# RMSNorm, gated convolution and dilated local attention, output projection, residual

A Trainium2 kernel in Tile, and a series of changes to it. Each change is traced through the code, then its result is given.

Phase A normalises and transposes `x`, multiplies it by `w_in` in split halves, and stores the transposed activations, q/k, v and gate rows to DRAM tensors. Phase B runs attention unit by unit: `qk`, `logits` and `exps` make probabilities, which are split into a high and a low fp16 half and transposed (in either order), the transpose either on TensorE (`by_pe`) or by a DMA out of an `SRC` buffer, and multiplied with V in `av`. In between, `fill` advances `conv_gen`, which runs the convolution matmuls chunk by chunk out of `hb` tiles through PSUM banks 0 to 2. At the end the attention groups are joined, gated, projected with `w_out` and added to `x`. Pool tiles share slots by tag, and the framework derives all waits from the accesses to each tile in code order.

## The inputs

The reference program's inputs, by name, type and shape:

~~~text
x: float32 [1, 4096, 1024]
norm_w: float32 [1024]
w_in: float32 [1024, 4096]
conv_w: float32 [3, 512]
conv_b: float32 [512]
q_norm_w: float32 [64]
k_norm_w: float32 [64]
rel_bias: float32 [32, 8]
w_out: float32 [1024, 1024]
~~~

## The kernel

This version passes the check below. Parts that the changes do not touch are left out, as marked.

~~~python
import math
from contextlib import ExitStack
import concourse.bass as bass
import concourse.tile as tile
from concourse import mybir
from concourse._compat import with_exitstack
import concourse._compat as _compat
def _warn_once_fixed(msg, *args, **kwargs):
    kwargs.pop("level", None)
_compat.warn_once_per_call_stack = _warn_once_fixed
_compat.log.warn_once_per_call_stack = _warn_once_fixed
F32 = mybir.dt.float32
F32R = mybir.dt.float32r
F16 = mybir.dt.float16
I32 = mybir.dt.int32
U16 = mybir.dt.uint16
AF = mybir.ActivationFunctionType
OP = mybir.AluOpType
AX = mybir.AxisListType
PSUM = bass.MemoryType.PSUM
DRAM = bass.MemoryType.DRAM
S = 4096
D = 1024
WC = 4 * D
H = 8
DH = 64
KT = D // 128
NT = S // 128
DILS = (1, 4, 16)
HALF = 64
NBK = 32
EPS = 1e-6
RW = 2 * (DH + 2)
P_SCALE = 16384.0
V_SCALE = 1024.0
QK_SCALE = 1024.0
H_SCALE = 512.0
W_TOP = 32768.0
BIG = 3.0e38
VEC = 383
CJ = (0, 2, 3, 1)
PTB = 4
CHUNKS = ((0, 1024, 71, 1), (1024, 2048, 79, 1), (2048, 3072, 87, 1), (3072, 4096, 94, 2))
SRCB = 2
LB = 3
WA = 3
WB = 4
WD = 12
LAG = 3
QZB = 4
def dap(t, off, dims):
    return bass.AP(tensor=t.tensor, offset=t.offset + off, ap=[list(d) for d in dims])
@with_exitstack
# ... lines 54 to 67 left out
):
# ... lines 69 to 72 left out
    dram = ctx.enter_context(tc.tile_pool(name="dram", bufs=1, space=DRAM))
    hT_d = [dram.tile([128, 4 * KT * 128], F16, name=f"hT{c}") for c in range(16)]
    qk_d = dram.tile([S, 4, 640], F16, name="qk_d")
    v_d = dram.tile([S, H, 128], F16, name="v_d")
    sz_d = dram.tile([S, 512], F32, name="sz_d")
    y_d = dram.tile([4, 128, S], F32, name="y_d")
    o_d0 = [dram.tile([S // 4, 4, RW], F32, name=f"o_d0_{i}") for i in range(4)]
    o_d = [None] + [dram.tile([S, 4, RW], F32, name=f"o_d{g}") for g in (1, 2)]
    def o_rows(g, t):
        rows = o_d[g][t * 128:(t + 1) * 128] if g else o_d0[t // 8][t % 8 * 128:(t % 8 + 1) * 128]
        return rows.rearrange("p a e -> p (a e)")
    vec_d = dram.tile([H, 3, VEC], F32, name="vec_d")
    bv_d = dram.tile([H, 3, 128, VEC], F32, name="bv_d")
    consts = ctx.enter_context(tc.tile_pool(name="consts", bufs=1))
    wpool = ctx.enter_context(tc.tile_pool(name="wpool", bufs=1))
    stage = [None]
    def bank(n, shape, dt=F32):
        return ps.tile(shape, dt, name=f"bank{n % 8}")
    identf = consts.tile([128, 128], F32, name="identf")
    alpha = consts.tile([128, 1], F32, name="alpha")
    cvec = consts.tile([128, DH], F32, name="cvec")
    cw = consts.tile([128, 4, 4], F32, name="cw")
    wsc = consts.tile([128, 8], F32, name="wsc")
    inv = consts.tile([128, 8], F32, name="inv")
    cz = consts.tile([128, 2], F32, name="cz")
    hb = {}
    def h_room(c, n):
        hb[c] = wpool.tile([128, 2, 2, KT, 128], F16, name=f"hb{n}")
        return hb[c]
    def split(hi, lo, src, hi_eng, lo_eng):
        if len(hi.shape) == 3 and len(src.shape) == 2:
            src = src.rearrange("p (a b) -> p a b", a=hi.shape[1])
        if hi_eng is nc.scalar:
            nc.scalar.activation(hi, src, AF.Copy)
        else:
            hi_eng.tensor_copy(hi, src)
        lo_eng.tensor_tensor(lo, src, hi.bitcast(F32), op=OP.subtract)
    def stage_in(src, eng=None):
        st = stage[0].tile([128, 512], F32, name="wst")
        (eng or nc.sync).dma_start(st if len(src.ap) == 2 else st.rearrange("p (a b) -> p a b", a=src.ap[1][1]), src)
        return st
    def w_tasks(pieces, ahead=3, eng=None):
        got = {}
        def dma(n):
            got[n] = stage_in(pieces[n][2], eng)
        def spl(n):
            hi, lo, _, he, le = pieces[n]
            hi, lo = (x() if callable(x) else x for x in (hi, lo))
            split(hi, lo, got.pop(n), he, le)
        tasks = [lambda n=n: dma(n) for n in range(ahead)]
        for n in range(len(pieces)):
            tasks.append(lambda n=n: spl(n))
            if n + ahead < len(pieces):
                tasks.append(lambda n=n: dma(n + ahead))
        return tasks
    def spaced(tasks, ahead, first, gap):
        out = tasks[:ahead] + [lambda: None] * first
        for task in tasks[ahead:]:
            out += [task] + [lambda: None] * gap
        return out
    def run_tasks(tasks, n=None):
        for _ in range(len(tasks) if n is None else min(n, len(tasks))):
            tasks.pop(0)()
    wo = {}
    def w_out_tile(i, part):
        n = 16 * (i // 8) + 4 * (i % 8 // 2) + 2 * (i % 2) + part
        wo[i, part] = wpool.tile([128, 512], F32R, name=f"w{n}")
        return wo[i, part]
    def w_out_pieces(g):
        pieces = []
        for i in range(8 * g, 8 * g + 8):
            kt, j = i // 2, i % 2
            src = w_out[kt * 128:(kt + 1) * 128, j * 512:(j + 1) * 512]
            pieces.append((lambda i=i: w_out_tile(i, 0), lambda i=i: w_out_tile(i, 1), src, nc.scalar, nc.gpsimd if i % 2 else nc.vector))
        return pieces
    phA = ExitStack()
    stage[0] = phA.enter_context(tc.tile_pool(name="stageA", bufs=4))
    pa = phA.enter_context(tc.tile_pool(name="pa", bufs=1))
    ps = ctx.enter_context(tc.tile_pool(name="ps", bufs=1, space=PSUM))
    wa = [pa.tile([128, 2, 512], F16, name=f"wa{n}") for n in range(32)]
    vinv = pa.tile([128, 512], F32, name="vinv")
    mhalf = pa.tile([128, H], F32, name="mhalf")
    nc.vector.memset(mhalf, -0.5)
    XT = {}
    xts = wpool.tile([128, 2, D], F32, name="hb3")
    xts = [pa.tile([128, D], F32, name="xt"), xts[:, 0], xts[:, 1]]
    def load_x(t):
        XT[t] = xts[t % 3]
        nc.sync.dma_start(XT[t], xf[t * 128:(t + 1) * 128, :])
    def w_in_piece(cg, kt):
        return w_in[kt * 128:(kt + 1) * 128, cg * 512:(cg + 1) * 512]
    raw = {}
    def load_raw(cg):
        for kt in range(KT):
            raw[cg, kt] = wpool.tile([128, 512], F32, name=f"w{(cg - 4) * 8 + kt}")
            nc.sync.dma_start(raw[cg, kt], w_in_piece(cg, kt))
    load_x(0)
    nwc = pa.tile([128, KT], F32, name="nwc")
# ... lines 171 to 177 left out
    jp = pa.tile([128, 128], I32, name="wk", bufs=3)
    nc.gpsimd.iota(jp, pattern=[[1, 128]], base=0, channel_multiplier=-1)
    nc.vector.tensor_scalar(identf, jp, 0.0, None, op0=OP.is_equal)
    ones = pa.tile([128, 128], F32, name="ones")
    nc.vector.tensor_scalar(ones, jp, 0.0, 1.0, op0=OP.mult, op1=OP.add)
    ones16 = pa.tile([128, 128], F16, name="ones16")
    nc.vector.tensor_scalar(ones16, jp, 0.0, 1.0, op0=OP.mult, op1=OP.add)
    def rsqrt1(ss, n, scale, tag):
        ms = pa.tile([128, n], F32, name="rs_m" + tag, bufs=4)
        r0 = pa.tile([128, n], F32, name="rs_r" + tag, bufs=4)
        nc.vector.tensor_scalar(ms, ss, scale, EPS, op0=OP.mult, op1=OP.add)
        nc.gpsimd.tensor_tensor(r0, ms, mhalf[:, :n], op=OP.pow)
        return ms, r0
    def rsqrt2(rs, a, b):
        ms, r0 = rs
        tt = pa.tile(ms.shape, F32, name=f"rs_t{ms.shape[1]}", bufs=2)
        nc.vector.tensor_tensor(tt, r0, r0, op=OP.mult)
        nc.vector.tensor_tensor(tt, tt, ms, op=OP.mult)
        nc.vector.tensor_scalar(tt, tt, a, b, op0=OP.mult, op1=OP.add)
        nc.vector.tensor_tensor(r0, r0, tt, op=OP.mult)
        return r0
    nws = pa.tile([128, 8, KT], F32, name="nws")
    wss = pa.tile([128, 8, KT], F32, name="wss")
    rqs = pa.tile([128, 2, 4], F32, name="rqs")
    def w_square(cg, kt, src):
        sq = pa.tile([128, D], F16, name="xsq")[:, 0:512]
        nc.scalar.activation(sq, src, AF.Square, scale=nwc[:, kt:kt + 1], accum_out=wss[:, cg, kt:kt + 1])
    def w_max(cg, kt, src):
        nc.vector.tensor_reduce(wss[:, cg, kt:kt + 1], src, axis=AX.X, op=OP.max, apply_absolute_value=True)
    def w_scale(cg, maxima=0):
# ... lines 208 to 211 left out
        tot = pa.tile([128, 2], F32, name="wtot", bufs=2)
# ... lines 213 to 231 left out
        if cg in (3, 7):
            nc.vector.tensor_scalar(cz[:, cg // 4:cg // 4 + 1], i, 0.5, None, op0=OP.mult)
    def w_split(hi, lo, src, cg, kt):
        s = nws[:, cg, kt:kt + 1]
        nc.scalar.activation(hi, src, AF.Copy, scale=s)
        nc.vector.scalar_tensor_tensor(lo, src, s, hi, op0=OP.mult, op1=OP.subtract)
    def spl(cg, kt):
        w = wa[(cg - 4) * 8 + kt]
        w_split(w[:, 0], w[:, 1], raw.pop((cg, kt)), cg, kt)
    def square(cg, n):
        w_square(cg, n, raw[cg, n])
        w_max(cg, n + 4, raw[cg, n + 4])
    wc = [[[None] * 4 for _ in range(4)] for _ in range(2)]
    def conv_w_tasks():
        tasks, got = [], {}
        todo = []
        for e, j in enumerate(CJ):
            todo += [(e, j, kt, 0) for kt in range(KT)] + [(e, j, kt, 1) for kt in range(KT)]
        def dma(n):
            e, j, kt, _ = todo[n]
            got[n] = stage_in(w_in_piece(j, kt))
        def use(n):
            e, j, kt, second = todo[n]
            src = got.pop(n)
            if not second:
                w_square(j, kt, src)
                if kt == KT - 1:
                    w_scale(j)
                return
            for sweep in range(2):
                if kt % 2 == 0:
                    wc[sweep][e][kt // 2] = wpool.tile([128, 2, 2, 256], F16, name=f"w{16 * sweep + 4 * e + kt // 2}")
                w = wc[sweep][e][kt // 2][:, kt % 2]
                w_split(w[:, 0], w[:, 1], src[:, 256 * sweep:256 * sweep + 256], j, kt)
        tasks += [lambda n=n: dma(n) for n in range(3)]
        for n in range(len(todo)):
# ... lines 268 to 271 left out
    HT = {}
    RX = {}
    def stats1(t):
        sq = pa.tile([128, D], F16, name="xsq")
        ss = pa.tile([128, 1], F32, name="ssx", bufs=2)
        nc.scalar.activation(sq, XT[t], AF.Square, accum_out=ss)
        RX[t] = rsqrt1(ss, 1, 1.0 / D, "x")
    def stats2(t):
        RX[t] = rsqrt2(RX[t], -0.5 * H_SCALE, 1.5 * H_SCALE)
    def h_views(t):
        c = t // 2
        b = (hb[c] if t % 2 else h_room(c, c % 3))[:, t % 2]
        HT[t] = (b[:, 0], b[:, 1])
        return HT[t]
    def x_transpose(t, b0=4):
        nc.vector.tensor_scalar(XT[t], XT[t], RX.pop(t), None, op0=OP.mult)
        out = []
        for g in range(2):
            p = bank(b0 + g, [128, 4, 128])
            for k in range(4):
                kt = 4 * g + k
                nc.tensor.transpose(p[:, k, :], XT[t][:, kt * 128:(kt + 1) * 128], identf)
            out.append(p)
        return out
    def x_parts(t, banks):
        hi, lo = h_views(t)
        for g, p in enumerate(banks):
            s = slice(4 * g, 4 * g + 4)
            nc.scalar.activation(hi[:, s], p, AF.Copy)
            nc.vector.tensor_tensor(lo[:, s], p, hi[:, s], op=OP.subtract)
    def x_split(t):
        parts = [pa.tile([128, D], F16, name=f"xs{i}", bufs=2) for i in range(2)]
        r = RX.pop(t)
        nc.scalar.activation(parts[0], XT[t], AF.Copy, scale=r)
        nc.vector.scalar_tensor_tensor(parts[1], XT[t], r, parts[0], op0=OP.mult, op1=OP.subtract)
        for to, src in zip(h_views(t), parts):
            nc.sync.dma_start(to, src, transpose=True)
    def load_h(n):
        if n < 32:
            nc.sync.dma_start(h_room(16 + n, (n + 1) % 4).rearrange("p a b k n -> p (a b k n)"), hT_d[n % 16])
    def h_store(c):
        nc.sync.dma_start(hT_d[c], hb.pop(c).rearrange("p a b k n -> p (a b k n)"))
    def mm(ts, j, cg, between=None, run=1):
        out = [bank(j + n, [128, 512]) for n in range(len(ts))]
        for k0 in range(0, KT, run):
            for n, (p, t) in enumerate(zip(out, ts)):
                hi, lo = HT[t]
                for kt in range(k0, k0 + run):
                    w = wa[(cg - 4) * 8 + kt]
                    nc.tensor.matmul(p, hi[:, kt, :], w[:, 0], start=kt == 0, stop=False)
                    nc.tensor.matmul(p, hi[:, kt, :], w[:, 1], start=False, stop=False)
                    nc.tensor.matmul(p, lo[:, kt, :], w[:, 0], start=False, stop=kt == KT - 1)
                    if n == len(ts) - 1:
                        for task in (between or {}).get(kt, ()):
                            task()
        return out
    Q16 = {}
    PQ = {}
    def post_qk1(t, which, p):
        sq = pa.tile([128, 512], F32, name="wk", bufs=3)
        nc.scalar.activation(sq, p, AF.Square)
        ss = pa.tile([128, H], F32, name="ssq", bufs=2)
        nc.vector.tensor_reduce(ss, sq.rearrange("p (h d) -> p h d", h=H), axis=AX.X, op=OP.add)
        PQ[t, which] = (p, rsqrt1(ss, H, rqs[:, int(which == "k"), 0:1], "q"))
    def post_qk2(t, which):
# ... lines 337 to 339 left out
        qn = pa.tile([128, H, DH], F32, name="wk", bufs=3)
        nc.vector.tensor_tensor(qn, p.rearrange("p (h d) -> p h d", h=H),
                                r[:, :, None].to_broadcast([128, H, DH]), op=OP.mult)
        if which == "q":
            nc.vector.tensor_tensor(qn, qn, cvec[:, None, :].to_broadcast([128, H, DH]), op=OP.mult)
        w, hi, lo = (4, slice(0, 4, 3), slice(1, 3)) if which == "q" else (6, slice(0, 4, 2), slice(4, 6))
        q16 = pa.tile([128, 4, w, DH], F16, name="h16", bufs=3)
        qn = qn.rearrange("p (a b) d -> p a b d", b=2)
        nc.scalar.activation(q16[:, :, hi], qn, AF.Copy)
        nc.vector.tensor_tensor(q16[:, :, lo], qn, q16[:, :, hi], op=OP.subtract)
        if which == "k":
            nc.gpsimd.tensor_copy(q16[:, :, 1:4:2], q16[:, :, hi])
        Q16[t, which] = q16
    def qk_store(t, which):
        a, b = (0, 256) if which == "q" else (256, 640)
        src = Q16.pop((t, which)).rearrange("p a b d -> p a (b d)")
        for r in range(4):
            row = r * (S // 4) + t * 32
            nc.sync.dma_start(qk_d[row:row + 32, :, a:b], src[r:128:4])
    def post_v(t, p):
        v16 = pa.tile([128, H, 128], F16, name="h16", bufs=3)
        v32 = pa.tile([128, 512], F32, name="wk", bufs=3)
        nc.vector.tensor_tensor(v32, p, vs, op=OP.mult)
        pv = v32.rearrange("p (h d) -> p h d", h=H)
        nc.scalar.activation(v16[:, :, 0:DH], pv, AF.Copy)
        nc.vector.tensor_tensor(v16[:, :, DH:128], pv, v16[:, :, 0:DH], op=OP.subtract)
        nc.sync.dma_start(v_d[t * 128:(t + 1) * 128], v16)
    def post_z(t, p):
        sz = pa.tile([128, 512], F32, name="wk", bufs=3)
        nc.scalar.activation(sz, p, AF.Tanh, scale=cz[:, 1:2])
        nc.vector.scalar_tensor_tensor(sz, sz, 1.0, p, op0=OP.add, op1=OP.mult)
        nc.gpsimd.tensor_tensor(sz, sz, vinv, op=OP.mult)
        nc.sync.dma_start(sz_d[t * 128:(t + 1) * 128], sz)
    vs = pa.tile([128, 512], F32, name="vs")
    VA = []
    def v_abs():
        for n in range(KT):
            VA.append(wpool.tile([128, 512], F16, name=f"w{n}"))
            nc.scalar.activation(VA[n], wa[16 + n][:, 0], AF.Abs)
    def v_sums():
        pcs = bank(1, [128, 512])
        for n in range(KT):
            nc.tensor.matmul(pcs, ones16, VA[n], start=n == 0, stop=n == KT - 1)
        nc.vector.tensor_scalar(vinv, pcs, 1e-30, None, op0=OP.max)
    def v_scales():
        nc.vector.reciprocal(vs, vinv)
        nc.vector.tensor_scalar(vs, vs, V_SCALE / H_SCALE, None, op0=OP.mult)
    def v_gate():
        nc.vector.tensor_scalar(vinv, vinv, inv[:, 6:7], inv[:, 7:8], op0=OP.mult, op1=OP.mult)
        nc.vector.tensor_scalar(vinv, vinv, 0.5 * H_SCALE / (V_SCALE * P_SCALE), None, op0=OP.mult)
    rb = pa.tile([NBK + 1, H], F32, name="rb")
    ria = pa.tile([128, 1], F32, name="ria")
    OH = {}
    def bias_load(g):
        if g == 0:
            nc.vector.memset(rb, 1.0)
            nc.sync.dma_start(rb[0:NBK, :], rel_bias)
        OH[g] = wpool.tile([128, 512], F32, name="w31")
        nc.sync.dma_start(OH[g][0:NBK + 1, 0:VEC], onehot[:, g, :])
    def bias_rows(g):
        if g == 0:
            nc.vector.reciprocal(ria, alpha)
        oh = OH.pop(g)
        bv = pa.tile([128, 512], F32, name="wk", bufs=3)
        p = bank(7, [128, 512])
        nc.tensor.matmul(p[0:H, 0:VEC], rb, oh[0:NBK + 1, 0:VEC], start=True, stop=True)
        nc.vector.tensor_scalar(bv[0:H, 0:VEC], p[0:H, 0:VEC], ria[0:H, :], BIG, op0=OP.mult, op1=OP.min)
        nc.sync.dma_start(vec_d[:, g, :], bv[0:H, 0:VEC])
    def bias_copies(h):
        nc.scalar.dma_start(dap(bv_d, h * 3 * 128 * VEC, [[128 * VEC, 3], [VEC, 128], [1, VEC]]),
                            dap(vec_d, h * 3 * VEC, [[VEC, 3], [0, 128], [1, VEC]]))
    def taps():
        for j in range(3):
            nc.sync.dma_start(cw[:, :, j], dap(conv_w, j * 512, [[1, 128], [128, 4]]))
        nc.sync.dma_start(cw[:, :, 3], dap(conv_b, 0, [[1, 128], [128, 4]]))
    def gains():
        nc.vector.scalar_tensor_tensor(cq[:, 2, :], cq[:, 0, :], -0.125, cq[:, 1, :], op0=OP.mult, op1=OP.mult)
        cab = pa.tile([128, DH], F32, name="cab")
        nc.vector.scalar_tensor_tensor(cab, cq[:, 2, :], -1.0, cq[:, 2, :], op0=OP.mult, op1=OP.max)
        cm = pa.tile([128, 2], F32, name="cm")
        nc.vector.tensor_reduce(cm[:, 0:1], cab, axis=AX.X, op=OP.max)
        nc.vector.tensor_scalar(cm[:, 0:1], cm[:, 0:1], 1e-30, None, op0=OP.max)
        nc.vector.tensor_scalar(alpha, cm[:, 0:1], 1.0 / (QK_SCALE * QK_SCALE), None, op0=OP.mult)
        nc.vector.reciprocal(cm[:, 1:2], cm[:, 0:1])
        nc.vector.tensor_scalar(cvec, cq[:, 2, :], cm[:, 1:2], QK_SCALE, op0=OP.mult, op1=OP.mult)
    cq = pa.tile([128, 3, DH], F32, name="cq")
# ... lines 426 to 439 left out
    def each(f, *a):
        return lambda: f(*a)
    def parts(cg):
        out = [each(spl, cg, kt) for kt in range(KT)]
        if cg < 7:
            for n, at in enumerate((3, 5, 7, 9)):
                out.insert(at, each(square, cg + 1, n))
        return out
# ... lines 448 to 470 left out
    for t in range(2, NT):
# ... lines 472 to 487 left out
        qk_store(t, "q")
        if t % 2 and t + 1 < NT:
            h_store(t // 2)
        post_qk2(t, "k")
# ... lines 492 to 509 left out
        if t == NT - 3:
            load_h(0)
        if t == NT - 2:
            load_h(1)
    run_tasks(tw)
    h_store(15)
    phA.close()
    phB = ExitStack()
    stage[0] = phB.enter_context(tc.tile_pool(name="stageB", bufs=WB))
    pb = phB.enter_context(tc.tile_pool(name="pb", bufs=1))
    qk_t = [pb.tile([128, S], F16, name=f"qk{j}") for j in range(3)]
    MB = [pb.tile([128, 259], F32, name=f"mb{g}") for g in range(2)]
    GB = [pb.tile([128, 257], F32, name=f"gb{g}") for g in range(2)]
    early = {}
    for name, w, bufs in (("cu", 256, 1), ("ct", 256, 1), ("cc", 257, 2)):
        early[name] = pb.tile([128, w], F32, name=name, bufs=bufs)
    qk_t.extend(pb.tile([128, S], F16, name=f"qk{j}") for j in (3, 4))
    def load_stacks(pr, j, a, b):
        nc.sync.dma_start(qk_t[j][:, a:b], qk_d[a:b, pr, 128 * j:128 * j + 128], transpose=True)
    first_loads = [lambda j=j, a=a: load_stacks(0, j, a, a + 1024) for a in range(0, S, 1024) for j in range(5)]
    run_tasks(first_loads, 3)
    YC, YA, PR = {}, {}, {}
    def y_src(t):
        return dap(y_d, t * 128, [[S, 128], [128 * S, 4], [1, 128]])
    def y_piece(t):
        a, b = divmod(t % 4, 2)
        at = (slice(None), slice(4 * a, 4 * a + 4), slice(128 * b, 128 * b + 128))
        YC[t] = tuple(r[at] for r in M["yc"])
        return (*YC[t], y_src(t), nc.scalar, nc.gpsimd)
    def conv_half(t, j):
        hi, lo = YC[t]
        PR[t, j] = p = bank(2 * t + j, [128, 512])
        for kt in range(4):
            w_h, w_l = wo[2 * kt + j, 0], wo[2 * kt + j, 1]
            nc.tensor.matmul(p, hi[:, kt, :], w_h, start=kt == 0, stop=False)
            nc.tensor.matmul(p, hi[:, kt, :], w_l, start=False, stop=False)
            yield
            nc.tensor.matmul(p, lo[:, kt, :], w_h, start=False, stop=False)
            yield
    M = {}
    def y_room():
        M["yc"] = [wpool.tile([128, KT, 256], F32R, name=f"hb{i + 1}") for i in range(2)]
    def c_room1():
        m = wpool.tile([128, 2048], F32, name="hb0")
        M["co", 0] = m[:, 0:1584]
        M["jn"] = [m[:, 1584 + 64 * i:1648 + 64 * i] for i in range(2)]
    def c_room2():
        m = pb.tile([128, 1152], F32, name="vt", bufs=2)
        M["sz", 0], M["ja0", 0] = m[:, 0:512], m[:, 512:1024]
        m = [pb.tile([128, 2048], F32, name=f"qk{j}") for j in range(5)]
        M["co", 1], M["co", 2] = m[0][:, 0:1584], m[1][:, 0:1584]
        M["sz", 1], M["sz", 2], M["ja2"], M["ja0", 1] = (m[2][:, 512 * i:512 * i + 512] for i in range(4))
        M["xr", 0], M["xr", 1], M["xr", 2] = m[3][:, 0:1024], m[3][:, 1024:2048], m[4][:, 0:1024]
        M["res", 0] = m[4][:, 1024:2048]
    def c_room4():
        M["res", 1] = pb.tile([128, 1024], F32, name="bt")
        M["ja1"] = pb.tile([128, 512], F32, name="bt0")
    def c_room3():
        y = wpool.tile([128, 4, 4, 128], F32R, name="hb3")
        M["ya"] = [(y[:, 2 * i], y[:, 2 * i + 1]) for i in range(2)]
    def c_load(t):
        co = M["co", t % 3]
        for g in range(3):
            nc.sync.dma_start(co[:, g * 528:(g + 1) * 528], o_rows(g, t))
        if t:
            sz_load(t)
    def sz_load(t):
        nc.sync.dma_start(M["sz", t % 3], sz_d[t * 128:(t + 1) * 128])
    def xr_load(t):
        nc.sync.dma_start(M["xr", t % 3], xf[t * 128:(t + 1) * 128])
    def join(t):
        ot = M["co", t % 3].rearrange("p (g h e) -> p g h e", g=3, h=H)
        nm, dn = ot[:, :, :, DH], ot[:, :, :, DH + 1]
        jn = M["jn"][t % 2]
        mn, den = jn[:, 0:H], jn[:, H:2 * H]
# ... lines 585 to 597 left out
        for g in (2, 0, 1):
            eng = nc.gpsimd if g == 2 else nc.vector
            eng.tensor_tensor(a[g], ot[:, g, :, 0:DH], w[:, g, :, None].to_broadcast([128, H, DH]), op=OP.mult)
        yield
        nc.vector.tensor_tensor(a[0], a[0], a[1], op=OP.add)
        nc.vector.tensor_tensor(a[0], a[0], a[2], op=OP.add)
        (nc.gpsimd if t > 1 else nc.vector).tensor_tensor(a[0], a[0], M["sz", t % 3].rearrange("p (h e) -> p h e", h=H), op=OP.mult)
    def y_transpose(t):
        ya = M["ja0", t % 2]
        YA[t] = p = bank(0 if t else 6, [128, 4, 128])
        for j in range(4):
            nc.tensor.transpose(p[:, j, :], ya[:, j * 128:(j + 1) * 128], identf)
    def y_split(t):
        split(*M["ya"][t % 2], YA.pop(t), nc.scalar, nc.vector)
    def y_planes(t):
        halves = M["ja0", t % 2].bitcast(U16).rearrange("p (c b) -> p b c", b=2)
        src = pb.tile([128, 2, 512], U16, name="L", bufs=LB)
        YA[t] = pb.tile([128, 2, 4, 128], U16, name="pt", bufs=PTB)
        nc.vector.tensor_copy(src[:, 0], halves[:, 0])
        nc.scalar.activation(src[:, 1], halves[:, 1], AF.Copy)
        nc.sync.dma_start(YA[t].rearrange("p b k c -> p (b k) c"), src.rearrange("p b c -> p (b c)"), transpose=True)
    def y_merge(t):
        planes = YA.pop(t)
        y32 = pb.tile([128, 4, 128], F32, name=f"src{t % 2}")
        to = y32.bitcast(U16).rearrange("p k (c b) -> p b k c", b=2)
        nc.vector.tensor_copy(to[:, 0], planes[:, 0])
        nc.scalar.activation(to[:, 1], planes[:, 1], AF.Copy)
        split(*M["ya"][t % 2], y32, nc.scalar, nc.vector)
    def attn_half(t, between=None):
        res, xr = M["res", t % 2], M["xr", t % 3]
        hi, lo = M["ya"][t % 2]
        for j in range(2):
            p = PR.pop((t, j))
            for kt in range(4):
                w_h, w_l = wo[2 * kt + 8 + j, 0], wo[2 * kt + 8 + j, 1]
                nc.tensor.matmul(p, hi[:, kt, :], w_h, start=False, stop=False)
                nc.tensor.matmul(p, hi[:, kt, :], w_l, start=False, stop=False)
                nc.tensor.matmul(p, lo[:, kt, :], w_h, start=False, stop=kt == 3)
            c = slice(j * 512, (j + 1) * 512)
            nc.vector.tensor_tensor(res[:, c], p, xr[:, c], op=OP.add)
            if between:
                next(between, None)
            if t == NT - 1:
                nc.sync.dma_start(of[t * 128:(t + 1) * 128, c], res[:, c])
        if t < NT - 1:
            nc.sync.dma_start(of[t * 128:(t + 1) * 128, :], res)
    bg = []
    todo = []
    def conv_tail(c, cg, m, gt):
        w = 257 if c == 15 else 256
        cc = ctile("cc", 257, 2)
        k = cw[:, cg, :]
        a = 1 if c == 0 else 0
        t0 = c * 256 - 1
        def f0():
            nc.vector.tensor_scalar(cc[:, :w], m[:, 0:w], k[:, 0:1], k[:, 3:4], op0=OP.mult, op1=OP.add)
        def f1():
            nc.vector.scalar_tensor_tensor(cc[:, :w], m[:, 1:1 + w], k[:, 1:2], cc[:, :w], op0=OP.mult, op1=OP.add)
        def f2():
            nc.vector.scalar_tensor_tensor(cc[:, :w], m[:, 2:2 + w], k[:, 2:3], cc[:, :w], op0=OP.mult, op1=OP.add)
            nc.gpsimd.tensor_tensor(cc[:, :w], cc[:, :w], gt[:, :w], op=OP.mult)
        def f3():
            nc.scalar.dma_start(y_d[cg, :, t0 + a:t0 + w], cc[:, a:w])
        return [f0, f1, f2] + [lambda: None] * 10 + [f3]
    def ctile(name, w, bufs=1):
        return early.pop(name) if name in early else pb.tile([128, w], F32, name=name, bufs=bufs)
    def conv_gen():
        ne = 0
        for n in range(32):
            sweep, c = divmod(n, 16)
            hi, lo = (hb[16 + n][:, :, i] for i in range(2))
            load_h(n + 2)
            for g in range(2):
                cg = 2 * sweep + g
                m, gt = MB[g], GB[g]
                if c == 0:
                    nc.vector.memset(m[:, 0:2], 0.0)
                    nc.vector.memset(gt[:, 0:1], 0.0)
                else:
                    nc.vector.tensor_copy(m[:, 0:2], m[:, 256:258])
                    nc.vector.tensor_copy(gt[:, 0:1], gt[:, 256:257])
                if c == 15:
                    nc.vector.memset(m[:, 258:259], 0.0)
                cu = ct = None
                for e, j in enumerate(CJ):
                    p = bank((2, 0, 1)[ne % 3], [128, 256])
                    pt = p.rearrange("p (a n) -> p a n", a=2)
                    ne += 1
                    for kt in range(KT):
                        w_h, w_l = (wc[sweep][e][kt // 2][:, kt % 2, i, 128 * g:128 * g + 128] for i in range(2))
                        nc.tensor.matmul(pt, w_h, hi[:, :, kt], start=kt == 0, stop=False)
                        nc.tensor.matmul(pt, w_h, lo[:, :, kt], start=False, stop=False)
                        nc.tensor.matmul(pt, w_l, hi[:, :, kt], start=False, stop=kt == KT - 1)
                        if kt < KT - 1:
                            yield
                    if j == 0:
                        cu = ctile("cu", 256)
                        nc.scalar.activation(cu, p, AF.Copy, scale=inv[:, 0:1])
                    elif j == 2:
                        nc.vector.scalar_tensor_tensor(m[:, 2:258], p, inv[:, 2:3], cu, op0=OP.mult, op1=OP.mult)
                    elif j == 3:
                        ct = ctile("ct", 256)
                        nc.scalar.activation(ct, p, AF.Tanh, scale=cz[:, 0:1])
                        nc.vector.scalar_tensor_tensor(ct, ct, 1.0, p, op0=OP.add, op1=OP.mult)
                    else:
                        nc.vector.scalar_tensor_tensor(gt[:, 1:257], p, inv[:, 1:2], ct, op0=OP.mult, op1=OP.mult)
                        todo.extend(conv_tail(c, cg, m, gt))
                    if n == 31 and g == 1:
                        new_w = w_tasks(w_out_pieces(1)[2 * e:2 * e + 2], 2, nc.scalar)
                        bg.extend(new_w[:2] + [lambda: None] * 6 + new_w[2:])
                    yield
                if n == 18 and g == 1:
                    bg.extend(spaced(w_tasks(w_out_pieces(0), WA, nc.scalar), WA, WD, 10))
                if n == 30 and g == 1:
                    y_room()
                    bg.extend(spaced(w_tasks([y_piece(t) for t in range(4)], WA), WA, 8, 2))
        c_room1()
        c_load(0)
        for t, j in ((0, 0), (0, 1), (1, 0)):
            yield from conv_half(t, j)
    dense = conv_gen()
    state = dict(done=False, owed=0.0)
    def fill(n):
        state["owed"] += n
        while state["owed"] >= 1.0 and not state["done"]:
            state["owed"] -= 1.0
            if bg:
                bg.pop(0)()
            if todo:
                todo.pop(0)()
            try:
                next(dense)
            except StopIteration:
                state["done"] = True
    bt = pb.tile([128, 2, 2, 256], F32, name="bt")
    bt0 = pb.tile([128, 2, 4, 128], F32, name="bt0")
    def load_bias(pr, g):
        at = [((2 * pr + i) * 3 + g) * 128 * VEC + 127 for i in range(2)]
        if g:
            for i in range(2):
                nc.sync.dma_start(bt[:, g - 1, i, :], dap(bv_d, at[i], [[VEC - 1, 128], [1, 256]]))
            return
        st = stage[0].tile([128, 512], F32, name="wst")
        for i in range(2):
            nc.sync.dma_start(st[:, 256 * i:256 * i + 256], dap(bv_d, at[i], [[VEC - 1, 128], [1, 256]]))
        for i in range(2):
            for j, c in enumerate((64, 0, 128, 64)):
# ... lines 745 to 748 left out
    VR = H * 128
    def v_rows(pr, tok, dims):
        return dap(v_d, tok * VR + pr * 256, dims)
    def load_v(pr, g, grp):
        d = DILS[g]
        vt = pb.tile([128, 9, 256], F16, name="vt", bufs=2)
# ... lines 755 to 777 left out
    for gi, (pr, g, grp) in enumerate(groups):
        d = DILS[g]
        for b in range(8):
# ... lines 781 to 788 left out
            U = dict(pr=pr, g=g, d=d, grp=grp, gi=gi, b=b, vidx=vidx, kn=256, c0=0)
# ... lines 790 to 804 left out
    VT, OT, ST, PT = {}, {}, {}, {}
    SRC = [pb.tile([128, 2, 2, 256], F16, name=f"src{i}") for i in range(SRCB)]
    for i in range(SRCB):
        nc.vector.memset(SRC[i], 0.0)
    def cols(t, at, rows=None):
        t = t if rows is None else t[rows]
        return bass.AP(tensor=t.tensor, offset=t.offset + at[0], ap=[list(t.ap[0])] + at[1])
    QN = {}
    def q_order(u):
        U = units[u]
        a = 256 * U["grp"] + 32 * U["b"]
        QN[u // 2] = [pb.tile([128, 256], F16, name=f"qn{i}", bufs=3) for i in range(2)]
        for i in range(2):
            nc.gpsimd.tensor_copy(QN[u // 2][i].rearrange("p (n r) -> p n r", r=4),
                                  qk_t[i].rearrange("p (r n) -> p n r", r=4)[:, a:a + 64])
    QZ = [[pb.tile([128, 128], F16, name=f"qz{n}_{i}") for i in range(2)] for n in range(QZB)]
# ... lines 821 to 823 left out
    def q_alone(u):
        U = units[u]
        q_t = QN[u // 2] if U["d"] == 1 else qk_t
        for i in range(2):
            half = slice(64 * i, 64 * i + 64)
            nc.gpsimd.tensor_copy(QZ[u % QZB][i][half], cols(q_t[i], U["qc"], half))
    KD = {}
    def k_dense(u):
        U = units[u]
        if U["d"] != 16:
            return
        a, r = U["grp"] * (S // 4), U["b"] // 2
        if U["b"] % 2 == 0:
            KD[u // 2] = [pb.tile([128, 256], F16, name=f"kd{r}_{j}") for j in range(3)]
        for j in ((0, 1), (2,))[U["b"] % 2]:
            nc.gpsimd.tensor_copy(KD[u // 2][j], qk_t[2 + j].rearrange("p (n r) -> p r n", r=4)[:, r, a // 4:a // 4 + 256])
    def qk(u):
        U = units[u]
        if U["b"] == 0:
            OT[U["gi"]] = pb.tile([128, 8, 2, DH + 2], F32, name="ot", bufs=2)
        kn = U["kn"]
        both = bank(3 + u % 2, [128, 2, 256])
        p = [both[:, i] for i in range(2)]
        qc, kc = U["qc"], U["kc"]
        q_t = QN[u // 2] if U["d"] == 1 else qk_t
        k_t = KD[u // 2] if U["d"] == 16 else qk_t[2:5]
        for i in range(2):
            nc.tensor.matmul(p[i][:, 0:kn], cols(q_t[i], qc), cols(k_t[i], kc), start=True, stop=False)
            nc.tensor.matmul(p[i][:, 0:kn], QZ[u % QZB][i], cols(k_t[2], kc), start=False, stop=True)
        ST[u] = p
    def logits(u):
        U = units[u]
        ot, kn, p = OT[U["gi"]], U["kn"], ST[u]
        L = pb.tile([128, 2, 256], F32, name="L", bufs=LB)
        if by_pe(u) and kn < 256:
            nc.gpsimd.memset(L[:, :, dead(U)], 0.0)
        L = L[:, :, U["c0"]:U["c0"] + kn]
        for i in range(2):
            bias = bt[:, U["g"] - 1, i] if U["g"] else bt0[:, i].rearrange("p a b -> p (a b)")
            nc.vector.tensor_tensor_reduce(
                out=L[:, i], in0=p[i][:, 0:kn], in1=bias[:, U["b0"]:U["b0"] + kn],
                scale=alpha, scalar=BIG, op0=OP.add, op1=OP.min, accum_out=ot[:, U["b"], i, DH:DH + 1])
        ST[u] = L
    def exps(u):
        U = units[u]
        ot, b, L = OT[U["gi"]], U["b"], ST[u]
        for i in range(2):
            nc.scalar.activation(L[:, i], L[:, i], AF.Exp, scale=-1.0,
                                 bias=ot[:, b, i, DH:DH + 1], accum_out=ot[:, b, i, DH + 1:DH + 2])
    def by_pe(u):
        return u % 2 == 1
    def dead(U):
        c0 = 192 if U["c0"] == 0 else 0
        return slice(c0, c0 + 64)
    def tr_pe(u):
        L = ST.pop(u)
        L = bass.AP(tensor=L.tensor, offset=L.offset - units[u]["c0"], ap=[list(L.ap[0]), [128, 4], [1, 128]])
        ST[u] = p = bank(5 + u // 2 % 2, [128, 4, 128])
        for n in range(4):
            nc.tensor.transpose(p[:, n, :], L[:, n, :], identf)
    def p_hi(u):
        U = units[u]
        if by_pe(u):
            PT[u] = pb.tile([128, 2, 2, 2, 128], F16, name="pt", bufs=PTB)
            nc.scalar.activation(PT[u][:, 0].rearrange("p a b q -> p (a b) q"), ST[u], AF.Copy, scale=P_SCALE)
            return
        src = SRC[u // 2 % SRCB]
        c = slice(U["c0"], U["c0"] + U["kn"])
        if U["kn"] < 256:
            nc.gpsimd.memset(src.rearrange("p a b c -> p (a b) c")[:, :, dead(U)], 0.0)
        nc.scalar.activation(src[:, 0, :, c], ST[u], AF.Copy, scale=P_SCALE)
    def p_lo(u):
        U = units[u]
        if by_pe(u):
            hi, lo = (PT[u][:, n].rearrange("p a b q -> p (a b) q") for n in range(2))
            nc.vector.scalar_tensor_tensor(lo, ST.pop(u), P_SCALE, hi, op0=OP.mult, op1=OP.subtract)
            return
        c = slice(U["c0"], U["c0"] + U["kn"])
        src = SRC[u // 2 % SRCB]
        nc.vector.scalar_tensor_tensor(src[:, 1, :, c], ST.pop(u), P_SCALE, src[:, 0, :, c], op0=OP.mult, op1=OP.subtract)
    def tr(u):
        PT[u] = pb.tile([128, 2, 2, 2, 128], F16, name="pt", bufs=PTB)
        nc.sync.dma_start(PT[u].rearrange("p a b c q -> p (a b c) q"), SRC[u // 2 % SRCB].rearrange("p a b c -> p (a b c)"), transpose=True)
    def av(u):
        U = units[u]
        pt = PT.pop(u)
        vt = VT[U["gi"]]
        p = bank(7, [128, 2, DH])
        for i in range(2):
            for j in range(2):
                v = vt[:, U["vidx"][j], i * 128:i * 128 + 128]
                hi, lo = (pt[:, n, i, j, :] for n in range(2))
                nc.tensor.matmul(p[:, i], hi, v[:, 0:DH], start=j == 0, stop=False)
                nc.tensor.matmul(p[:, i], hi, v[:, DH:], start=False, stop=False)
                nc.tensor.matmul(p[:, i], lo, v[:, 0:DH], start=False, stop=j == 1)
        nc.scalar.activation(OT[U["gi"]][:, U["b"], :, 0:DH], p, AF.Copy)
    def o_store(gi):
        U = units[8 * gi]
# ... lines 922 to 933 left out
    NU = len(units)
    start, mid = 112, 184
    weight = [1 + (0.2 if u % 96 >= 70 and u < 288 else 0) for u in range(NU)]
    pers = [w * steps / sum(ws) for ws, steps in ((weight[:mid], 1024 - start), (weight[mid:], 1024 + 24)) for w in ws]
    fill(17)
# ... lines 939 to 952 left out
    for u in range(NU):
        U = units[u]
# ... lines 955 to 961 left out
        if u >= LAG:
            av(u - LAG)
        if u + QZB + 2 < NU and units[u + QZB + 2]["d"] == 1 and units[u + QZB + 2]["b"] % 2 == 0:
            q_order(u + QZB + 2)
        if u + QZB + 1 < NU:
# ... lines 967 to 976 left out
        if u + 3 == NU:
            c_room4()
        if u > 8 and U["b"] == LAG + 1:
            o_store(U["gi"] - 1)
        if U["b"] == LAG and U["gi"] + 1 < len(groups):
            VT[U["gi"] + 1] = load_v(*groups[U["gi"] + 1])
        fill(pers[u] / 2)
        if u + 1 < NU and by_pe(u + 1):
            tr_pe(u + 1)
        if state["done"]:
            for _ in range(4):
                if bg:
                    bg.pop(0)()
        pr = U["pr"]
        if u == 4:
# ... lines 992 to 1073 left out
_INS = ['x', 'norm_w', 'w_in', 'conv_w', 'conv_b', 'q_norm_w', 'k_norm_w', 'rel_bias', 'w_out']
_OUTS = [((1, 4096, 1024), 'float32')]
def kernel(**inputs):
# ... lines 1077 to 1084 left out
    for name, a in named:
        arrays[f"in_{name}_dram"] = a
        args.append(nc.dram_tensor(f"in_{name}_dram", a.shape, _mybir.dt.from_np(a.dtype), kind="ExternalInput").ap())
    for i, (shape, dtype) in enumerate(_OUTS):
        dt = _mybir.dt.from_np(_np.dtype(dtype))
        args.append(nc.dram_tensor(f"out_{i}_dram", shape, dt, kind="ExternalOutput").ap())
# ... lines 1091 to 1096 left out
~~~

## The check

Each version is built for the chip and then run in the instruction-level simulator with its race detector on. The run must end, and the outputs must be finite and agree with the reference within bounds. A version can fail by a data race (a PSUM bank conflict among them), a semaphore race, a deadlock, NaN or inf, wrong values, a read of memory that it has not written, or a refusal by the build. The simulator fills memory that was never written with NaN and refuses most reads of bytes that still belong to an earlier tile. Tile gives a tile its slot at its first write; tiles of one tag take their slots in the order in which the code first writes them, while other ready work may be reordered; a deadlock over slots is found when the kernel is built.

## Change 1, to the kernel above

~~~diff
--- before.py
+++ after.py
@@ -41,7 +41,7 @@
 CJ = (0, 2, 3, 1)
 PTB = 4
 CHUNKS = ((0, 1024, 71, 1), (1024, 2048, 79, 1), (2048, 3072, 87, 1), (3072, 4096, 94, 2))
-SRCB = 2
+SRCB = 3
 LB = 3
 WA = 3
 WB = 4
@@ -307,8 +307,8 @@
         for to, src in zip(h_views(t), parts):
             nc.sync.dma_start(to, src, transpose=True)
     def load_h(n):
-        if n < 32:
-            nc.sync.dma_start(h_room(16 + n, (n + 1) % 4).rearrange("p a b k n -> p (a b k n)"), hT_d[n % 16])
+        if n < 16:
+            nc.sync.dma_start(h_room(16 + n, (n + 1) % 3).rearrange("p a b k n -> p (a b k n)"), hT_d[n])
     def h_store(c):
         nc.sync.dma_start(hT_d[c], hb.pop(c).rearrange("p a b k n -> p (a b k n)"))
     def mm(ts, j, cg, between=None, run=1):
@@ -518,8 +518,9 @@
     stage[0] = phB.enter_context(tc.tile_pool(name="stageB", bufs=WB))
     pb = phB.enter_context(tc.tile_pool(name="pb", bufs=1))
     qk_t = [pb.tile([128, S], F16, name=f"qk{j}") for j in range(3)]
-    MB = [pb.tile([128, 259], F32, name=f"mb{g}") for g in range(2)]
-    GB = [pb.tile([128, 257], F32, name=f"gb{g}") for g in range(2)]
+    mg = wpool.tile([128, 3, 516], F32, name="hb3")
+    mg = [pb.tile([128, 516], F32, name="mg"), *(mg[:, g] for g in range(3))]
+    MB, GB = [t[:, 0:259] for t in mg], [t[:, 259:516] for t in mg]
     early = {}
     for name, w, bufs in (("cu", 256, 1), ("ct", 256, 1), ("cc", 257, 2)):
         early[name] = pb.tile([128, w], F32, name=name, bufs=bufs)
@@ -548,9 +549,9 @@
             yield
     M = {}
     def y_room():
-        M["yc"] = [wpool.tile([128, KT, 256], F32R, name=f"hb{i + 1}") for i in range(2)]
+        M["yc"] = [wpool.tile([128, KT, 256], F32R, name=f"hb{2 * i}") for i in range(2)]
     def c_room1():
-        m = wpool.tile([128, 2048], F32, name="hb0")
+        m = wpool.tile([128, 2048], F32, name="hb1")
         M["co", 0] = m[:, 0:1584]
         M["jn"] = [m[:, 1584 + 64 * i:1648 + 64 * i] for i in range(2)]
     def c_room2():
@@ -663,13 +664,12 @@
         return early.pop(name) if name in early else pb.tile([128, w], F32, name=name, bufs=bufs)
     def conv_gen():
         ne = 0
-        for n in range(32):
-            sweep, c = divmod(n, 16)
-            hi, lo = (hb[16 + n][:, :, i] for i in range(2))
-            load_h(n + 2)
-            for g in range(2):
-                cg = 2 * sweep + g
-                m, gt = MB[g], GB[g]
+        for c in range(16):
+            hi, lo = (hb[16 + c][:, :, i] for i in range(2))
+            load_h(c + 2)
+            for cg in range(4):
+                sweep, g = divmod(cg, 2)
+                m, gt = MB[cg], GB[cg]
                 if c == 0:
                     nc.vector.memset(m[:, 0:2], 0.0)
                     nc.vector.memset(gt[:, 0:1], 0.0)
@@ -702,15 +702,14 @@
                     else:
                         nc.vector.scalar_tensor_tensor(gt[:, 1:257], p, inv[:, 1:2], ct, op0=OP.mult, op1=OP.mult)
                         todo.extend(conv_tail(c, cg, m, gt))
-                    if n == 31 and g == 1:
+                    if c == 15 and cg == 3:
                         new_w = w_tasks(w_out_pieces(1)[2 * e:2 * e + 2], 2, nc.scalar)
                         bg.extend(new_w[:2] + [lambda: None] * 6 + new_w[2:])
                     yield
-                if n == 18 and g == 1:
-                    bg.extend(spaced(w_tasks(w_out_pieces(0), WA, nc.scalar), WA, WD, 10))
-                if n == 30 and g == 1:
+                if c == 15 and cg == 1:
                     y_room()
-                    bg.extend(spaced(w_tasks([y_piece(t) for t in range(4)], WA), WA, 8, 2))
+                    bg.extend(spaced(w_tasks(w_out_pieces(0), WA, nc.scalar), WA, 4, 1))
+                    bg.extend(spaced(w_tasks([y_piece(t) for t in range(4)], WA), WA, 0, 1))
         c_room1()
         c_load(0)
         for t, j in ((0, 0), (0, 1), (1, 0)):
@@ -871,14 +870,16 @@
             nc.scalar.activation(L[:, i], L[:, i], AF.Exp, scale=-1.0,
                                  bias=ot[:, b, i, DH:DH + 1], accum_out=ot[:, b, i, DH + 1:DH + 2])
     def by_pe(u):
-        return u % 2 == 1
+        return u % 3 == 1
+    def src_of(u):
+        return SRC[(u - (u + 1) // 3) % SRCB]
     def dead(U):
         c0 = 192 if U["c0"] == 0 else 0
         return slice(c0, c0 + 64)
     def tr_pe(u):
         L = ST.pop(u)
         L = bass.AP(tensor=L.tensor, offset=L.offset - units[u]["c0"], ap=[list(L.ap[0]), [128, 4], [1, 128]])
-        ST[u] = p = bank(5 + u // 2 % 2, [128, 4, 128])
+        ST[u] = p = bank(5, [128, 4, 128])
         for n in range(4):
             nc.tensor.transpose(p[:, n, :], L[:, n, :], identf)
     def p_hi(u):
@@ -887,7 +888,7 @@
             PT[u] = pb.tile([128, 2, 2, 2, 128], F16, name="pt", bufs=PTB)
             nc.scalar.activation(PT[u][:, 0].rearrange("p a b q -> p (a b) q"), ST[u], AF.Copy, scale=P_SCALE)
             return
-        src = SRC[u // 2 % SRCB]
+        src = src_of(u)
         c = slice(U["c0"], U["c0"] + U["kn"])
         if U["kn"] < 256:
             nc.gpsimd.memset(src.rearrange("p a b c -> p (a b) c")[:, :, dead(U)], 0.0)
@@ -899,16 +900,16 @@
             nc.vector.scalar_tensor_tensor(lo, ST.pop(u), P_SCALE, hi, op0=OP.mult, op1=OP.subtract)
             return
         c = slice(U["c0"], U["c0"] + U["kn"])
-        src = SRC[u // 2 % SRCB]
+        src = src_of(u)
         nc.vector.scalar_tensor_tensor(src[:, 1, :, c], ST.pop(u), P_SCALE, src[:, 0, :, c], op0=OP.mult, op1=OP.subtract)
     def tr(u):
         PT[u] = pb.tile([128, 2, 2, 2, 128], F16, name="pt", bufs=PTB)
-        nc.sync.dma_start(PT[u].rearrange("p a b c q -> p (a b c) q"), SRC[u // 2 % SRCB].rearrange("p a b c -> p (a b c)"), transpose=True)
+        nc.sync.dma_start(PT[u].rearrange("p a b c q -> p (a b c) q"), src_of(u).rearrange("p a b c -> p (a b c)"), transpose=True)
     def av(u):
         U = units[u]
         pt = PT.pop(u)
         vt = VT[U["gi"]]
-        p = bank(7, [128, 2, DH])
+        p = bank(6 + u % 2, [128, 2, DH])
         for i in range(2):
             for j in range(2):
                 v = vt[:, U["vidx"][j], i * 128:i * 128 + 128]
~~~

The change runs all four `cg` groups per chunk in one pass of 16 chunks, keeps `MB`/`GB` partly in `hb3`, and puts every third unit on the PE path with three `SRC` buffers. Two things are to be checked: whether each earlier tile of `hb0` to `hb3` can be finished before the next one of its tag is written, and whether `src_of` keeps units in flight in separate buffers.

`load_h(c + 2)` opens chunk c and takes tag index `(c + 3) % 3`, which chunk c-1 held under `(n + 1) % 3`. The matmuls reading chunk c-1 stand earlier in the code and need nothing from the new load. Chunks 13, 14 and 15 are the last on `hb2`, `hb0` and `hb1`; `y_room()` follows chunks 13 and 14, and `c_room1()` follows the whole loop. No `load_h` tile uses `hb3` any more: `mg` follows the `x` rows there, and the tails reading `mg` need nothing from the `ya` tile of `c_room3`. `w_out_pieces(0)` takes `w0` to `w15`, the weights of sweep 0, whose last matmuls are those of c = 15, cg = 1, earlier in the code. These slots can all be handed on.

`by_pe` takes u % 3 == 1. For u = 0, 2, 3, 5, 6, 8 `src_of` yields 0, 1, 2, 0, 1, 2, so a buffer returns after four or five units. The kernel above reuses a buffer after four (even u, `u // 2 % SRCB` with two buffers), and the diff leaves the unit loop's calls alone. `p_hi`, `p_lo` and `tr` all call `src_of(u)`, so each unit fills and transposes one buffer, and the next `p_hi` there is ordered behind that transpose.

Verdict: it passes the check.

Result: the version passed the check.

## Change 2, to the kernel above

~~~diff
--- before.py
+++ after.py
@@ -518,8 +518,9 @@
     stage[0] = phB.enter_context(tc.tile_pool(name="stageB", bufs=WB))
     pb = phB.enter_context(tc.tile_pool(name="pb", bufs=1))
     qk_t = [pb.tile([128, S], F16, name=f"qk{j}") for j in range(3)]
-    MB = [pb.tile([128, 259], F32, name=f"mb{g}") for g in range(2)]
-    GB = [pb.tile([128, 257], F32, name=f"gb{g}") for g in range(2)]
+    mg = wpool.tile([128, 3, 516], F32, name="hb3")
+    mg = [pb.tile([128, 516], F32, name="mg"), *(mg[:, g] for g in range(3))]
+    MB, GB = [t[:, 0:259] for t in mg], [t[:, 259:516] for t in mg]
     early = {}
     for name, w, bufs in (("cu", 256, 1), ("ct", 256, 1), ("cc", 257, 2)):
         early[name] = pb.tile([128, w], F32, name=name, bufs=bufs)
@@ -548,9 +549,9 @@
             yield
     M = {}
     def y_room():
-        M["yc"] = [wpool.tile([128, KT, 256], F32R, name=f"hb{i + 1}") for i in range(2)]
+        M["yc"] = [wpool.tile([128, KT, 256], F32R, name=f"hb{2 * i}") for i in range(2)]
     def c_room1():
-        m = wpool.tile([128, 2048], F32, name="hb0")
+        m = wpool.tile([128, 2048], F32, name="hb1")
         M["co", 0] = m[:, 0:1584]
         M["jn"] = [m[:, 1584 + 64 * i:1648 + 64 * i] for i in range(2)]
     def c_room2():
~~~

The change moves part of `MB` and `GB` into a `wpool` tile named `hb3` and renames the `hb` tags that `y_room` and `c_room1` take. Two things are to be checked: whether no `load_h` tile needs the slot of `hb3` while `mg` is in use, and whether the `hb0` and `hb2` tiles can have their last reads before `M["yc"]` is written.

Chunk n begins with `load_h(n + 2)`; at n = 0 this loads chunk 2 into tag `(2 + 1) % 4`, `hb3`. `MB[1]` and `GB[1]` lie in `mg`, also tagged `hb3`, whose first write is `nc.vector.memset(m[:, 0:2], 0.0)` at n = 0, g = 1, later in the code. The tag has one slot, so the memset waits for chunk 2's matmuls.

Banks go by `(2, 0, 1)[ne % 3]`. Chunk 0, g = 1 has ne = 4 to 7 on banks 0, 1, 2, 0. The result of ne = 5 leaves bank 1 only through the write to `m[:, 2:258]`, and that of ne = 7 leaves bank 0 only through `gt[:, 1:257]`. Both targets are in `mg`, which has no slot. Chunk 1's first matmul, ne = 8, therefore waits for bank 1, and chunk 2, starting at ne = 16 on bank 0, waits behind ne = 7. `hb3` is never released, and the circle is closed.

For `M["yc"]`, `hb2` ends with chunk 29 and `hb0` with chunk 31. A second clash, `load_h(6)` against the live `mg`, stands only in chunk 4.

Verdict: it deadlocks.

Result: the version deadlocked.

~~~text
DeadlockException: Deadlock detected!
Tile hb3_6562 (needed by I-6727, InstMemset from kernel.py::675) is waiting for a slot of tag 'hb3' (without tag= or offset=, a tile's tag is its name) of pool 'wpool' (bufs=1); all of that tag's slots are held by hb3_6594.
Tile bank1_6846 (needed by I-6847, InstMatmult from kernel.py::689) is waiting for a slot of tag 'bank1' (without tag= or offset=, a tile's tag is its name) of pool 'ps' (bufs=1); all of that tag's slots are held by bank1_6759.
If the tiles on a line above must be live at the same time, raise bufs= for their tag or give some of them another tag.
  line 1092, in kernel: with _tile.TileContext(nc) as tc:
~~~

## Change 3, on top of change 1

~~~diff
--- before.py
+++ after.py
@@ -900,7 +900,7 @@
             nc.vector.scalar_tensor_tensor(lo, ST.pop(u), P_SCALE, hi, op0=OP.mult, op1=OP.subtract)
             return
         c = slice(U["c0"], U["c0"] + U["kn"])
-        src = src_of(u)
+        src = SRC[u // 2 % SRCB]
         nc.vector.scalar_tensor_tensor(src[:, 1, :, c], ST.pop(u), P_SCALE, src[:, 0, :, c], op0=OP.mult, op1=OP.subtract)
     def tr(u):
         PT[u] = pb.tile([128, 2, 2, 2, 128], F16, name="pt", bufs=PTB)
~~~

The change makes `p_lo` pick its source buffer by `SRC[u // 2 % SRCB]`, while `p_hi` and `tr` keep `src_of(u)`. Two things are to be checked: whether both expressions name the same buffer for every unit outside `by_pe`, and whether the low half that `tr` transposes is the one computed from that unit's own high half.

`SRCB` is 3 and `by_pe` removes u % 3 == 1. For u = 0, 2, 3, 5, 6, 8, 9, 11, 12, 14, 15, 17 `src_of` gives 0, 1, 2, 0, 1, 2, 0, 1, 2, 0, 1, 2. `u // 2 % SRCB` gives 0, 1, 1, 2, 0, 1, 1, 2, 0, 1, 1, 2. They agree only at 0, 2, 15 and 17, so eight of these twelve units split over two buffers, and the pattern repeats every 18 units.

Take u = 6. `p_hi` writes its high half to `SRC[1]`, while `p_lo` reads and writes `SRC[0]`, so it subtracts a half that `p_hi` never fills for unit 6. `tr` then transposes `SRC[1]`. Apart from zeroing by `memset`, the writers of the low half there are `p_lo` of units 2, 3, 8, 9 and so on, never of 6. At unit 3 `p_lo` had likewise subtracted the high half in `SRC[1]`, which belongs to another unit, leaving a difference the size of the probabilities themselves. `av` adds `lo` times V to the sum, so foreign values enter the attention output. The initial `memset` of `SRC` keeps everything finite; the numbers are simply wrong.

Verdict: it gives wrong values.

Result: the version gave wrong values.

~~~text
output 0 (1, 4096, 1024): relative error 2.669e-01 (under 2e-2 is asked for); farthest at (0, 2331, 542): -3.1724672317504883 for -0.4032773971557617
~~~

## Change 4, on top of change 1

~~~diff
--- before.py
+++ after.py
@@ -307,8 +307,8 @@
         for to, src in zip(h_views(t), parts):
             nc.sync.dma_start(to, src, transpose=True)
     def load_h(n):
-        if n < 16:
-            nc.sync.dma_start(h_room(16 + n, (n + 1) % 3).rearrange("p a b k n -> p (a b k n)"), hT_d[n])
+        if n < 32:
+            nc.sync.dma_start(h_room(16 + n, (n + 1) % 4).rearrange("p a b k n -> p (a b k n)"), hT_d[n % 16])
     def h_store(c):
         nc.sync.dma_start(hT_d[c], hb.pop(c).rearrange("p a b k n -> p (a b k n)"))
     def mm(ts, j, cg, between=None, run=1):
@@ -904,12 +904,12 @@
         nc.vector.scalar_tensor_tensor(src[:, 1, :, c], ST.pop(u), P_SCALE, src[:, 0, :, c], op0=OP.mult, op1=OP.subtract)
     def tr(u):
         PT[u] = pb.tile([128, 2, 2, 2, 128], F16, name="pt", bufs=PTB)
-        nc.sync.dma_start(PT[u].rearrange("p a b c q -> p (a b c) q"), src_of(u).rearrange("p a b c -> p (a b c)"), transpose=True)
+        nc.sync.dma_start(PT[u].rearrange("p a b c q -> p (a b c) q"), SRC[u // 2 % SRCB].rearrange("p a b c -> p (a b c)"), transpose=True)
     def av(u):
         U = units[u]
         pt = PT.pop(u)
         vt = VT[U["gi"]]
-        p = bank(6 + u % 2, [128, 2, DH])
+        p = bank(7, [128, 2, DH])
         for i in range(2):
             for j in range(2):
                 v = vt[:, U["vidx"][j], i * 128:i * 128 + 128]
~~~

The change gives `load_h` its bound of 32 and its four `hb` tags again, indexes the buffer in `tr` by `u // 2`, and puts every `av` result in bank 7. Two things are to be checked: whether the `load_h` tiles and `mg` can share the tag `hb3` without waiting on each other, and whether `tr` reads the buffer that `p_hi` and `p_lo` filled for its unit.

In chunk 0 `load_h(c + 2)` loads chunk 2 into tag `(2 + 1) % 4`, `hb3`. `mg` has the same tag and holds `MB[1]` to `MB[3]` and `GB[1]` to `GB[3]`; its first write, `nc.vector.memset(m[:, 0:2], 0.0)` at cg = 1, comes after that load in the code. With one slot, the memset waits until chunk 2's matmuls have read `hb3`.

Each cg uses four values of ne, each chunk sixteen. At cg = 1, ne = 5 sits in bank 1, and only the write to `m[:, 2:258]` in `mg` empties it. That write has no slot to go to. cg = 2 starts with ne = 8, again `(2, 0, 1)[8 % 3]`, bank 1, and its first matmul waits. Chunk 2 starts at ne = 32, also bank 1, behind it. So chunk 2 is never read, `hb3` is never released, and the memset never runs.

`tr` holds a second fault: for u = 3 `p_hi` and `p_lo` fill `SRC[2]`, but `SRC[3 // 2 % 3]` is `SRC[1]`. That would spoil values only in a run, while the slot circle already stops the build.

Verdict: it deadlocks.

Result: the version deadlocked.

~~~text
DeadlockException: Deadlock detected!
Tile hb3_6562 (needed by I-6729, InstMemset from kernel.py::674) is waiting for a slot of tag 'hb3' (without tag= or offset=, a tile's tag is its name) of pool 'wpool' (bufs=1); all of that tag's slots are held by hb3_6596.
Tile bank1_6846 (needed by I-6847, InstMatmult from kernel.py::688) is waiting for a slot of tag 'bank1' (without tag= or offset=, a tile's tag is its name) of pool 'ps' (bufs=1); all of that tag's slots are held by bank1_6761.
If the tiles on a line above must be live at the same time, raise bufs= for their tag or give some of them another tag.
  line 1092, in kernel: with _tile.TileContext(nc) as tc:
~~~

## Change 5, on top of change 1

~~~diff
--- before.py
+++ after.py
@@ -879,7 +879,7 @@
     def tr_pe(u):
         L = ST.pop(u)
         L = bass.AP(tensor=L.tensor, offset=L.offset - units[u]["c0"], ap=[list(L.ap[0]), [128, 4], [1, 128]])
-        ST[u] = p = bank(5, [128, 4, 128])
+        ST[u] = p = bank(5 + u // 2 % 2, [128, 4, 128])
         for n in range(4):
             nc.tensor.transpose(p[:, n, :], L[:, n, :], identf)
     def p_hi(u):
@@ -888,7 +888,7 @@
             PT[u] = pb.tile([128, 2, 2, 2, 128], F16, name="pt", bufs=PTB)
             nc.scalar.activation(PT[u][:, 0].rearrange("p a b q -> p (a b) q"), ST[u], AF.Copy, scale=P_SCALE)
             return
-        src = src_of(u)
+        src = SRC[u // 2 % SRCB]
         c = slice(U["c0"], U["c0"] + U["kn"])
         if U["kn"] < 256:
             nc.gpsimd.memset(src.rearrange("p a b c -> p (a b) c")[:, :, dead(U)], 0.0)
~~~

The change lets `tr_pe` alternate between banks 5 and 6 by `u // 2`, and makes `p_hi` pick its source buffer by the same quotient. Two things are to be checked: whether `p_hi` writes the buffer that `p_lo` and `tr` take from `src_of(u)`, and whether the `tr_pe` and `av` tiles sharing `bank6` can each be released before the next is written.

For u = 3 `p_hi` takes `SRC[3 // 2 % 3]`, `SRC[1]`, while `src_of(3)` is `SRC[2]`. Over units 0 to 17 outside `by_pe` the two indices agree only at 0, 2, 15 and 17; the other eight units differ. `p_lo` subtracts whatever high half it finds in `src_of(u)`, so in the columns `c` high plus low can still add up to the unit's values.

For `U["kn"] < 256`, however, `p_hi` also zeroes the 64 columns of `dead(U)` in both halves, and now does so in the other buffer. `p_lo` writes only `c`. `tr` transposes all 256 columns of `src_of(u)`, where the dead ones keep what other units left, and `av` multiplies every one of them with `vt`. Foreign probabilities enter these units' numerators, while the sum from `exps` lacks them.

A `tr_pe` tile in `bank6` is read by `p_hi` and `p_lo`, which need only one of four `pt` slots; `av(u - 4)`, which frees one, stands before `tr_pe(u)` in the code. An `av` tile leaves by one copy into `OT`. The banks are handed on; the values are wrong.

Verdict: it gives wrong values.

Result: the version gave wrong values.

~~~text
output 0 (1, 4096, 1024): relative error 5.525e-02 (under 2e-2 is asked for); farthest at (0, 4011, 640): -0.9178929328918457 for 0.5746073722839355
~~~

## Change 6, on top of change 1

~~~diff
--- before.py
+++ after.py
@@ -904,12 +904,12 @@
         nc.vector.scalar_tensor_tensor(src[:, 1, :, c], ST.pop(u), P_SCALE, src[:, 0, :, c], op0=OP.mult, op1=OP.subtract)
     def tr(u):
         PT[u] = pb.tile([128, 2, 2, 2, 128], F16, name="pt", bufs=PTB)
-        nc.sync.dma_start(PT[u].rearrange("p a b c q -> p (a b c) q"), src_of(u).rearrange("p a b c -> p (a b c)"), transpose=True)
+        nc.sync.dma_start(PT[u].rearrange("p a b c q -> p (a b c) q"), SRC[u // 2 % SRCB].rearrange("p a b c -> p (a b c)"), transpose=True)
     def av(u):
         U = units[u]
         pt = PT.pop(u)
         vt = VT[U["gi"]]
-        p = bank(6 + u % 2, [128, 2, DH])
+        p = bank(7, [128, 2, DH])
         for i in range(2):
             for j in range(2):
                 v = vt[:, U["vidx"][j], i * 128:i * 128 + 128]
~~~

The change makes `tr` read `SRC[u // 2 % SRCB]` instead of `src_of(u)`, and puts every `av` result in bank 7. Two things are to be checked: whether the buffer that `tr` transposes is, for every unit outside `by_pe`, the one that `p_hi` and `p_lo` wrote, and whether each `av` result is copied out of bank 7 before the next `av` writes there.

`p_hi` and `p_lo` fill `src_of(u)`. For u = 0, 2, 3, 5, 6, 8, 9, 11, 12, 14, 15, 17 that is buffer 0, 1, 2, 0, 1, 2, 0, 1, 2, 0, 1, 2. `tr` reads `SRC[u // 2 % SRCB]` with `SRCB` = 3, which is 0, 1, 1, 2, 0, 1, 1, 2, 0, 1, 1, 2. Only units 0, 2, 15 and 17 match. At u = 3 the probabilities lie in `SRC[2]`, while `tr` transposes `SRC[1]`, which `p_hi` and `p_lo` fill for units 2, 6, 11 and so on, never for 3. `PT[3]` thus holds both halves of another unit's probabilities, or of none.

`bank7` has one slot. Each `av` writes it with twelve matmuls, and one `nc.scalar.activation` copies it into `OT`. The next `av` takes the slot after that copy, and the copy needs nothing from a later `av`, so this place holds.

`av(3)` then multiplies unit 3's V rows by those foreign probabilities, while the sum kept by `exps` belongs to unit 3. The accesses are ordered and all buffers were set by `memset`, so the outcome is wrong numbers for eight of every twelve such units.

Verdict: it gives wrong values.

Result: the version gave wrong values.

~~~text
output 0 (1, 4096, 1024): relative error 3.202e-01 (under 2e-2 is asked for); farthest at (0, 627, 934): 0.6597360372543335 for -2.1484932899475098
~~~
